# A change to a kernel

A Trainium2 kernel in Tile for eight cores. Each change is traced through the code before it is run; then its result is given, and at the end why.

## The inputs

From the reference program:

~~~python
D_MODEL = 1024
BATCH = 1
SEQ = 512
DEPTH = 2
GRID_W = 64
CTX_LEN = 256
HEAD_DIM = 64
NORM_EPS = 1e-6
NA_HEADS = 8
NA_WIN_ROWS = 8
NA_WIN_COLS = 16
NA_W = NA_HEADS * HEAD_DIM
SW_HEADS = 8
SW_KV_HEADS = 2
SW_WINDOW = 128
SW_BLOCK = 128
SW_QW = SW_HEADS * HEAD_DIM
SW_KVW = SW_KV_HEADS * HEAD_DIM
ROPE_THETA = 10000.0
ROPE_FREQS = HEAD_DIM // 4
CONV_WIDTH = 512
CONV_K = 3
D_FF = -(-8 * D_MODEL // (3 * 256)) * 256
N_BRANCHES = 3
IN_SPLITS = (NA_W, NA_W, NA_W, SW_QW, SW_KVW, SW_KVW, CONV_WIDTH, CONV_WIDTH, CONV_WIDTH, N_BRANCHES * D_MODEL)
N_IN = sum(IN_SPLITS)
kernel_name = "hybrid_dit_natten_swa_shortconv"
_drawn_inputs = setup_float32
def setup_float32(seed: int = 0) -> dict:
    key = jax.random.key(0)
    ks = jax.random.split(key, 20)
    f32 = jnp.float32
    def nrm(k, shape, scale):
        return jax.random.normal(k, shape, f32) * scale
    return {
        "x": nrm(ks[0], (BATCH, SEQ, D_MODEL), 1.0),
        "c": nrm(ks[1], (BATCH, D_MODEL), 1.0),
        "ctx": nrm(ks[2], (BATCH, CTX_LEN, D_MODEL), 1.0),
        "c_ctx": nrm(ks[3], (D_MODEL,), 1.0),
        "w_ada": nrm(ks[4], (DEPTH, D_MODEL, 6 * D_MODEL), 0.5 * D_MODEL ** -0.5),
        "b_ada": nrm(ks[5], (DEPTH, 6 * D_MODEL), 0.02),
        "norm1_g": 1.0 + nrm(ks[6], (DEPTH, D_MODEL), 0.02),
        "norm2_g": 1.0 + nrm(ks[7], (DEPTH, D_MODEL), 0.02),
        "w_in": nrm(ks[8], (DEPTH, D_MODEL, N_IN), D_MODEL ** -0.5),
        "b_gate": nrm(ks[9], (DEPTH, N_BRANCHES * D_MODEL), 0.02),
        "na_rpb": nrm(ks[10], (DEPTH, NA_HEADS, 2 * NA_WIN_ROWS - 1, 2 * NA_WIN_COLS - 1), 0.1),
        "sw_sink": nrm(ks[11], (DEPTH, SW_HEADS), 1.0),
        "conv_w": nrm(ks[12], (DEPTH, CONV_K, CONV_WIDTH), CONV_K ** -0.5),
        "w_br_a": nrm(ks[13], (DEPTH, NA_W, D_MODEL), NA_W ** -0.5),
        "w_br_b": nrm(ks[14], (DEPTH, SW_QW, D_MODEL), SW_QW ** -0.5),
        "w_br_c": nrm(ks[15], (DEPTH, CONV_WIDTH, D_MODEL), CONV_WIDTH ** -0.5),
        "w_o": nrm(ks[16], (DEPTH, D_MODEL, D_MODEL), D_MODEL ** -0.5),
        "w_ffn_up": nrm(ks[17], (DEPTH, D_MODEL, 2 * D_FF), D_MODEL ** -0.5),
        "w_ffn_down": nrm(ks[18], (DEPTH, D_FF, D_MODEL), D_FF ** -0.5),
        "final_norm_g": 1.0 + nrm(ks[19], (D_MODEL,), 0.02),
    }
def setup_float32(seed=0):
    import zlib
    import numpy as np
    out = dict(_drawn_inputs(seed))
    spreads = {}
    factors = {'norm1_g': 5.477,
     'norm2_g': 26.578,
     'b_gate': 8.0,
     'na_rpb': 64.0,
     'sw_sink': 8.0,
     'final_norm_g': 7.929}
    for name, (base, spread) in spreads.items():
        noise = np.random.default_rng([zlib.crc32(name.encode()), seed]).standard_normal(out[name].shape)
        drawn = base * np.exp(spread * noise) if base else spread * noise
        out[name] = __import__('jax').numpy.asarray(drawn.astype(out[name].dtype))
    for name, factor in factors.items():
        out[name] = (out[name] * factor).astype(out[name].dtype)
    return out
def setup_inputs():
    return {k: jnp.asarray(v).astype(jnp.bfloat16) for k, v in setup_float32(0).items()}
~~~

## The kernel

This version passes the check below. Parts that the changes do not touch are left out, as marked.

~~~python
from concourse import mybir
import concourse.bass as bass
import numpy as np
import ml_dtypes
ALU = mybir.AluOpType
ACTF = mybir.ActivationFunctionType
AXL = mybir.AxisListType
BF = mybir.dt.bfloat16
F32 = mybir.dt.float32
AX = ("core_a", "core_b", "hbm")
NEG = -1.0e30
def input_shard_spec():
    return {
        "na_rpb": (None, AX, None, None),
        "sw_sink": (None, AX),
        "conv_w": (None, None, AX),
    }
def _constants():
    ident = np.eye(128, dtype=np.float32)
    perm = np.zeros((128, 128), np.float32)
    for d in range(32):
        perm[64 + 32 + d, 64 + d] = -1.0
# ... lines 23 to 57 left out
def kernel(tc, ins, outs):
# ... lines 59 to 63 left out
    scr = nc.dram_tensor("rpb_pad", [2, 512], BF)
    toe = nc.dram_tensor("rpb_toe", [6, 16, 15, 32], BF)
    toe2 = nc.dram_tensor("rpb_rows", [6, 16, 8, 256], BF)
    from contextlib import ExitStack
    with ExitStack() as es:
# ... lines 69 to 75 left out
        def ps1(dt=F32):
            return pp.tile([128, 512] if dt == F32 else [128, 1024], dt, name="pb1", tag="pb1")
        def ps2():
            return pp2.tile([128, 1024], F32, name="pb2", tag="pb2")
        SYNC = mybir.DependencyInfo(mybir.DependencyClass.Sync, mybir.DependencyReason.DATA)
        def hold(dma, on):
            if on is not None:
                tc.add_manual_dep(dma.ins, on.ins.name, SYNC, reason="keep the DMA queues free for an exchange")
        flow = []
        def bulk(dma, on=None):
            hold(dma, on)
            if len(flow) >= 3:
                hold(dma, flow[-3])
            flow.append(dma)
        pid = nc.sync.partition_id()
        sy, ac = nc.sync, nc.scalar
        ksm = cp.tile([128, 384], BF, name="ksm")
        prc = cp.tile([16, 128], BF, name="prc")
        prm1 = cp.tile([128, 128], BF, name="prm1")
        prm2 = cp.tile([20, 128], BF, name="prm2")
        xall = wp.tile([128, 6, 1024], BF, name="xall", tag="wab")
        xin = [xall[:, i, :] for i in range(6)]
        epst = cp.tile([128, 1], F32, name="epst")
# ... lines 99 to 104 left out
        W = [dict(), dict()]
        def load_ada(l, part, on=None):
            wa = ins["w_ada"][l].rearrange("(k p) n -> p k n", p=128)
            if part == 0:
                t = wp.tile([128, 8, 256], BF, name="wadaA", tag="wadaA")
                bulk(sy.dma_start(out=t[:], in_=wa[:, :, 0:2048][:, :, bass.ds(pid * 256, 256)]), on)
            else:
                t = wp.tile([128, 8, 512], BF, name="wadaB", tag="wadaB")
                bulk(sy.dma_start(out=t[:], in_=wa[:, :, 2048:6144][:, :, bass.ds(pid * 512, 512)]), on)
            W[l]["ada%d" % part] = t
        def load_qkv(l, on=None):
            w = ins["w_in"][l].rearrange("(k p) n -> p k n", p=128)
            t = wp.tile([128, 8, 9, 64], BF, name="wqkv", tag="wqkv")
            def seg(i, lo, hi, off):
                (bulk if l else hold)(sy.dma_start(out=t[:, :, i, :], in_=w[:, :, lo:hi][:, :, bass.ds(off, 64)]), on)
            seg(0, 0, 512, pid * 64)
            seg(1, 1536, 2048, pid * 64)
# ... lines 122 to 129 left out
        def load_gate(l, on=None):
            w = ins["w_in"][l].rearrange("(k p) n -> p k n", p=128)
            t = wp.tile([128, 8, 3, 128], BF, name="wgate", tag="wgate")
            for j in range(3):
                bulk(sy.dma_start(out=t[:, :, j, :], in_=w[:, :, 3840 + 1024 * j:4864 + 1024 * j][:, :, bass.ds(pid * 128, 128)]), on)
            W[l]["gate"] = t
        def load_br(l, on=None):
            u = wp.tile([128, 8, 512], BF, name="wc", tag="wc")
            wc = ins["w_br_c"][l].rearrange("(r p) n -> p r n", p=64)
            bulk(sy.dma_start(out=u[0:64], in_=wc[:, :, 0:512]), on)
            bulk(sy.dma_start(out=u[64:128], in_=wc[:, :, 512:1024]), on)
            t = wp.tile([128, 8, 1024], BF, name="wab", tag="wab")
            wa = ins["w_br_a"][l].rearrange("(r p) n -> p r n", p=64)
            wb = ins["w_br_b"][l].rearrange("(r p) n -> p r n", p=64)
            for i in range(2):
                bulk(sy.dma_start(out=t[0:64, 4 * i:4 * i + 4], in_=wa[:, 4 * i:4 * i + 4]), on)
                bulk(sy.dma_start(out=t[64:128, 4 * i:4 * i + 4], in_=wb[:, 4 * i:4 * i + 4]), on)
            W[l]["ab"], W[l]["c"] = t, u
        def load_wo(l, on=None):
            t = wp.tile([128, 8, 1024], BF, name="wo", tag="wo")
            wv = ins["w_o"][l].rearrange("(k p) n -> p k n", p=128)
            for i in range(4):
                bulk(sy.dma_start(out=t[:, 2 * i:2 * i + 2], in_=wv[:, 2 * i:2 * i + 2]), on)
            W[l]["o"] = t
        def load_up(l, on=None):
            t = wp.tile([128, 8, 2, 352], BF, name="wup", tag="wup")
            wv = ins["w_ffn_up"][l].rearrange("(k p) n -> p k n", p=128)
            for i in range(2):
                bulk(sy.dma_start(out=t[:, :, i, :], in_=wv[:, :, 2816 * i:2816 * (i + 1)][:, :, bass.ds(pid * 352, 352)]), on)
            W[l]["up"] = t
        def load_down(l, on=None):
            t = wp.tile([128, 3, 1024], BF, name="wdn", tag="wdn")
            for j in range(3):
                n = 128 if j < 2 else 96
                bulk(sy.dma_start(out=t[0:n, j, :], in_=ins["w_ffn_down"][l][bass.ds(pid * 352 + 128 * j, n), :]), on)
            W[l]["down"] = t
        load_ada(0, 0)
        for i in range(4):
# ... lines 168 to 174 left out
        ones = cp.tile([128, 128], BF, name="ones")
        nc.vector.memset(ones[:], 1.0)
        prT = cp.tile([128, 164], F32, name="prT")
        PF, PBG, PCV, PC = 128, 136, 142, 148
# ... lines 179 to 181 left out
        dummy = cp.tile([1, 1], F32, name="dummy")
        def table(f):
            nc.scalar.activation(dummy[:], epst[0:1, 0:1], f)
        table(ACTF.Exp)
        cth = cp.tile([128, 16], F32, name="cth")
        nc.scalar.activation(cth[:], prT[:, PC:PC + 16], ACTF.Tanh, scale=0.5)
        csf = cp.tile([128, 16], F32, name="csf")
        nc.vector.scalar_tensor_tensor(out=csf[:], in0=cth[:], scalar=1.0, in1=prT[:, PC:PC + 16], op0=ALU.add, op1=ALU.mult)
        csb = cp.tile([128, 8, 2], BF, name="csb")
        nc.vector.tensor_scalar(out=csb[:].rearrange("p k v -> p v k"), in0=csf[:].rearrange("p (v k) -> p v k", v=2),
                                scalar1=0.5, scalar2=None, op0=ALU.mult)
        KNA = cp.tile([128, 768], BF, name="KNA")
        KSW = cp.tile([128, 768], BF, name="KSW")
        U = cp.tile([128, 772], BF, name="U")
        QSW = cp.tile([128, 768], BF, name="QSW")
# ... lines 197 to 202 left out
        def stream(nm, v, T):
            s = Stream()
            s.nm, s.v, s.T, s.N, s.c0, s.u0 = nm, v, T, 8 * T, (0, 512)[v], (1, 515)[v]
            s.H = cp.tile([128, 8, 8, T], BF, name="H" + nm)
            s.G = cp.tile([128, 8, 3, T], BF, name="G" + nm)
            s.C = cp.tile([128, 8, T], BF, name="C" + nm)
            s.AB = cp.tile([128, 8, T], BF, name="AB" + nm)
            s.np, s.mp = (4, 2) if v == 0 else (2, 4)
            s.DR = [cp.tile([128, 8, s.mp, T], BF, name="DR%s%d" % (nm, j)) for j in range(s.np)]
            s.xT = cp.tile([128, 8, T], F32, name="xT" + nm)
            s.H0 = s.H[:].rearrange("p r k t -> p (r k t)").rearrange("p (k n) -> p k n", k=8)
            return s
        X, C = stream("x", 0, 64), stream("c", 1, 32)
        X.pieces, C.pieces = ((0, 2), (2, 3), (5, 3)), ((0, 8),)
        def half(i):
            s = Stream()
            s.nm, s.v, s.T, s.N, s.np, s.mp, s.pieces = "cx"[i], 0, 32, 256, 2, 4, X.pieces
            sl = slice(32 * i, 32 * i + 32)
            s.H, s.xT = X.H[:, :, :, sl], X.xT[:, :, sl]
            s.DR = [X.DR[2 * i + j][:].rearrange("p r m t -> p (r m t)").rearrange("p (r m t) -> p r m t", r=8, m=4) for j in range(2)]
            return s
        HALF = [half(0), half(1)]
        mat = [cp.tile([128, 8, 4], F32, name="ma%d" % l) for l in range(2)]
        mbt = [cp.tile([128, 8, 8], F32, name="mb%d" % l) for l in range(2)]
        oall = X.H[:].rearrange("p r k t -> p (r k t)").rearrange("p (r n) -> p r n", r=8)
        shared = [t[:] for s in (X, C) for t in [s.H, s.G, s.C, s.AB] + s.DR] + [t[:] for t in mat + mbt]
        cc = es.enter_context(tc.collective(replica_groups=G8, shared_outs=shared, sems=48))
        semi = [0]
        def xchg(dst, src, **kw):
            sm = cc.sems[semi[0]]
            semi[0] += 1
            inc = cc.remote_dma_broadcast_einops(dst, src, remote_sem=sm, **kw)
            cc.wait_inc(sm, inc, acquire=[dst])
        MOD = [dict(), dict()]
        K = {}
        def bc(ap, n, t):
            return ap.to_broadcast([128, n, t])
        def ada_mm(l, part):
            nb = 2 if part == 0 else 4
            w = W[l]["ada%d" % part]
            ps = ps1()
            for mm in range(nb):
                for k in range(8):
                    nc.tensor.matmul(ps[:, 2 * mm:2 * mm + 2], lhsT=w[:, k, 128 * mm:128 * mm + 128], rhs=csb[:, k, :],
                                     start=(k == 0), stop=(k == 7))
            t = sp.tile([128, 2 * nb], F32, name="mods_s%d%d" % (l, part), bufs=1)
            nc.vector.tensor_copy(out=t[:], in_=ps[:, 0:2 * nb])
            xchg((mat if part == 0 else mbt)[l][:], t[:], repeat="R p f -> S p R f")
        def ada_fin(l, part):
            d = (mat if part == 0 else mbt)[l][:]
            n = 16 if part == 0 else 32
            md = cp.tile([128, n, 2], F32, name="mod%d_%d" % (l, part))
            c0 = 48 * l + 16 * part
            nc.vector.tensor_tensor(out=md[:], in0=d.rearrange("p r (m v) -> p (r m) v", v=2),
                                    in1=prT[:, c0:c0 + n].unsqueeze(2).to_broadcast([128, n, 2]), op=ALU.add)
            m = MOD[l]
            def scale(sc, goff, name):
                t = cp.tile([128, 8, 2], F32, name=name)
                nc.vector.scalar_tensor_tensor(out=t[:], in0=sc, scalar=1.0,
                                               in1=prT[:, goff:goff + 8].unsqueeze(2).to_broadcast([128, 8, 2]),
                                               op0=ALU.add, op1=ALU.mult)
                return t
            if part == 0:
                m["sh1"] = md[:, 0:8, :]
                m["s1"] = scale(md[:, 8:16, :], 96 + 8 * l, "s1_%d" % l)
            else:
                nc.vector.tensor_scalar(out=md[:, 0:8, :], in0=md[:, 0:8, :], scalar1=0.5, scalar2=None, op0=ALU.mult)
                m["g1"], m["sh2"], m["g2"] = md[:, 0:8, :], md[:, 8:16, :], md[:, 24:32, :]
                m["s2"] = scale(md[:, 16:24, :], 112 + 8 * l, "s2_%d" % l)
        ss0 = cp.tile([128, 6], F32, name="ss0")
        sd0 = cp.tile([128, 6], F32, name="sd0")
        rs0 = cp.tile([128, 6], F32, name="rs0")
        dg0 = cp.tile([128, 6, 128], BF, name="dg0")
        wps = ps1()
        def heat0(n):
            for _ in range(n):
                nc.tensor.matmul(wps[:, 0:384], lhsT=ident, rhs=ksm[:], start=True, stop=True)
        def sq(i):
            if i in (1, 3):
                j1 = tp.tile([128, 1024], BF, name="junk", tag="t1", bufs=1)
                nc.vector.scalar_tensor_tensor(out=j1[:], in0=xin[i], scalar=1.0, in1=xin[i], op0=ALU.mult, op1=ALU.mult,
                                               accum_out=ss0[:, i:i + 1])
            else:
                j2 = tp.tile([128, 1024], BF, name="junk2", tag="t2", bufs=1)
                nc.scalar.activation(j2[:], xin[i], ACTF.Square, accum_out=ss0[:, i:i + 1])
        def rs_diag(a, b):
            nc.scalar.activation(sd0[:, a:b], ss0[:, a:b], ACTF.Sqrt, scale=1.0 / 1024, bias=epst[:])
            nc.vector.reciprocal(rs0[:, a:b], sd0[:, a:b])
            for q in range(a, b):
                nc.vector.tensor_scalar(out=dg0[:, q, :], in0=ident, scalar1=rs0[:, q:q + 1], scalar2=None, op0=ALU.mult)
# ... lines 293 to 304 left out
        nc.vector.tensor_copy(out=prT[:, 0:128], in_=t_ps[:, 0:128])
        ada_fin(0, 0)
        def late_loads():
            scr_ap, toe_ap = scr[:, :], toe[:, :, :, :]
            offs = (0, -8, -16)
            xown = tp.tile([96, 1024], BF, name="xown", tag="xown", bufs=1)
            kbg = cp.tile([128, 768 + 256 + 1024], BF, name="kbg")
            zt = cp.tile([2, 512], BF, name="zt")
            sinkb = cp.tile([128, 2], BF, name="sinkb")
# ... lines 314 to 323 left out
            t = wp.tile([128, 8, 3, 128], BF, name="wgate", tag="wgate")
            W[0]["gate"] = t
            w = ins["w_in"][0].rearrange("(k p) n -> p k n", p=128)
            def gl(j):
                sy.dma_start(out=t[:, :, j, :], in_=w[:, :, 3840 + 1024 * j:4864 + 1024 * j][:, :, bass.ds(pid * 128, 128)])
# ... lines 329 to 331 left out
            def toe1(l):
                for i in range(3):
                    sy.dma_start(out=toe[3 * l + i].rearrange("i a j -> a i j"),
                                 in_=bass.AP(tensor=scr_ap.tensor, offset=l * 512 + 16 + 15 + offs[i], ap=[[31, 15], [-1, 16], [1, 32]]))
            def toe_2(l):
                for i in range(3):
                    idx = 3 * l + i
                    sy.dma_start(out=toe2[idx], in_=bass.AP(tensor=toe_ap.tensor, offset=idx * 7680 + 7 * 32, ap=[[480, 16], [-32, 8], [1, 256]]))
            def raw_(l):
                rr = []
                for i in range(3):
                    raw = tp.tile([128, 8, 32], BF, name="rpbraw%d%d" % (l, i), tag="rpbraw%d%d" % (l, i), bufs=1)
                    sy.dma_start(out=raw[:].rearrange("p k j -> p (k j)"), in_=toe2[3 * l + i].rearrange("c r j -> (c r) j"))
                    rr.append(raw)
                K["rr%d" % l] = rr
            toe1(0)
# ... lines 348 to 363 left out
        def nab_make(l):
            row = []
            for i in range(3):
                bt = cp.tile([128, 256], BF, name="nab%d" % i, tag="nab%d" % i)
                nc.gpsimd.tensor_tensor(
                    out=bt[:].rearrange("p (g c k) -> p g k c", g=4, k=8),
                    in0=K["rr%d" % l][i][:].rearrange("p k (g c) -> p g k c", g=4),
                    in1=K["mna"][i].rearrange("p (g c k) -> p g k c", g=4, k=8), op=ALU.add)
                row.append(bt)
            K["nab%d" % l] = row
        hbg = cp.tile([128, 6], F32, name="hbg")
        convd = cp.tile([128, 6, 128], BF, name="convd")
        def warm(n, rhs):
            p = ps1()
            w = rhs.shape[-1]
            for _ in range(n):
                nc.tensor.matmul(p[:, 0:w], lhsT=ident, rhs=rhs, start=True, stop=True)
        def add_gated(s, acc, a, n, gate):
            if isinstance(acc, list):
# ... lines 383 to 386 left out
            if n != 4 or s.T != 64:
                sl = slice(a, a + n)
                t = tp.tile([128, 8, s.T], F32, name="rt", tag="rt" + s.nm, bufs=1)
                nc.vector.tensor_tensor(out=t[:, sl], in0=acc[:, 0:n * s.T].rearrange("p (m t) -> p m t", m=n),
# ... lines 391 to 396 left out
        def resid(s, st, acc, a, n, gate, sc, vsq=False):
            T, sl = s.T, slice(a, a + n)
            if a == 0:
                st["xs"] = tp.tile([128, 8, T], BF, name="xsq", tag="xsq" + s.nm, bufs=1)
                st["xn"] = tp.tile([128, 8, T], F32, name="xn", tag="xn" + s.nm, bufs=1)
            add_gated(s, acc, a, n, gate)
            if vsq:
                nc.vector.tensor_tensor(out=st["xs"][:, sl], in0=s.xT[:, sl], in1=s.xT[:, sl], op=ALU.mult)
            else:
                nc.scalar.activation(st["xs"][:, sl], s.xT[:, sl], ACTF.Square)
            if a + n == 8:
# ... lines 408 to 410 left out
        def stat_mm(s, st, a, n):
            if a == 0:
                st["ss"] = ps1()
            for k in range(a, a + n):
                nc.tensor.matmul(st["ss"][:, 0:s.T], lhsT=ones[:], rhs=st["xs"][:, k, :], start=(k == 0), stop=(k == 7))
        def rstd(s, st, exp=True):
            T = s.T
            sd = sp.tile([128, T], F32, name="sd", tag="sd" + s.nm, bufs=1)
            nc.scalar.activation(sd[:], st["ss"][:, 0:T], ACTF.Sqrt, scale=1.0 / 1024, bias=epst[:])
            if exp:
                table(ACTF.Exp)
            rs = sp.tile([128, T], F32, name="rs", tag="rs" + s.nm, bufs=1)
            nc.vector.reciprocal(rs[:], sd[:])
            return rs
        def norm_mod(s, st, sh, keep=0, exp=True):
            T = s.T
            rs = rstd(s, st, exp)
            h = tp.tile([128, 8, T], BF, name="hs", tag="hs" + s.nm, bufs=1)
            for a, n in s.pieces:
                sl = slice(a, a + n)
                nc.vector.tensor_tensor(out=st["xn"][:, sl], in0=st["xn"][:, sl], in1=rs[:].unsqueeze(1).to_broadcast([128, n, T]), op=ALU.mult)
                nc.vector.tensor_tensor(out=h[:, sl], in0=st["xn"][:, sl], in1=bc(sh[:, sl, s.v:s.v + 1], n, T), op=ALU.add)
                xchg(s.H[:, :, sl, :], h[:, sl, :], repeat="R p k t -> S p R k t")
                if keep:
                    warm(keep, h[:, sl, :].rearrange("p k t -> p (k t)"))
        def attend(units, fillers, spread):
            live = [dict() for _ in units]
            def stage0(i):
                live[i]["S"] = ps2()
                units[i]["qk"](live[i]["S"])
            def stage1(i):
                u, d = units[i], live[i]
                n = u["n"]
                negm = sp.tile([128, 1], F32, name="negm", tag="negm")
                nc.vector.reduce_max(negm[:], d["S"][:, 0:n], axis=AXL.X, negate=True)
                d["P"] = tp.tile([128, 641], BF, name="P", tag="P")
                d["rsum"] = sp.tile([128, 1], F32, name="rsum", tag="rsum")
                nc.scalar.activation(d["P"][:, 0:n], d["S"][:, 0:n], ACTF.Exp, bias=negm[:], accum_out=d["rsum"][:])
            def stage1c(i):
                u, d = units[i], live[i]
                nk = len(u["v"])
                rinv = sp.tile([128, 1], F32, name="rinv", tag="rinv")
                nc.vector.reciprocal(rinv[:], d["rsum"][:])
                nc.vector.tensor_scalar(out=d["P"][:, 0:128 * nk], in0=d["P"][:, 0:128 * nk], scalar1=rinv[:], scalar2=None, op0=ALU.mult)
            def stage2(i):
                u, d = units[i], live[i]
                nk = len(u["v"])
                d["pt"] = ps1(BF)
                for j in range(nk):
                    nc.tensor.transpose(d["pt"][:, 128 * j:128 * j + 128], d["P"][:, 128 * j:128 * j + 128], ident)
            def stage2c(i):
                u, d = units[i], live[i]
                nk = len(u["v"])
                pt = d["pt"]
                d["PT"] = tp.tile([128, 640], BF, name="PT", tag="PT")
                if u["sw"]:
                    nc.scalar.copy(d["PT"][:, 0:nk * 128], pt[:, 0:nk * 128])
                else:
                    nc.vector.tensor_copy(out=d["PT"][:, 0:nk * 128], in_=pt[:, 0:nk * 128])
            def stage3(i):
                u, d = units[i], live[i]
                d["o"] = o = ps1()
                nk = len(u["v"])
                for j, vc in enumerate(u["v"]):
                    nc.tensor.matmul(o[:, 0:128], lhsT=vc, rhs=d["PT"][:, 128 * j:128 * j + 128], start=(j == 0), stop=(j == nk - 1))
# ... lines 476 to 498 left out
        def layer(l):
            L = Layer()
            L.m, L.l = MOD[l], l
            L.buf = {}
            return L
        def rhs(L, s, k, H=None):
            if L.l == 0 and H is None:
                return s.H0[:, k, :]
            return s.H[:, :, k, :]
        def proj(L, s, w_ap):
            p = ps1()
            for k in range(8):
                L.last = nc.tensor.matmul(p[:, 0:s.N], lhsT=w_ap(k), rhs=rhs(L, s, k), start=(k == 0), stop=(k == 7))
            return p
        def to_gm(dst):
            return dst.rearrange("p (g c r) -> p r g c", g=8, r=8)
        def from_nat(src):
            return src.rearrange("p (r g c) -> p r g c", g=8, r=8)
        def tiles_qkv(L):
            L.QNA = tp.tile([128, 768], BF, name="QNA", tag="QNA", bufs=1)
            L.VTN = tp.tile([128, 768], BF, name="VTN", tag="VTN", bufs=1)
            L.VTS = tp.tile([128, 512], BF, name="VTS", tag="VTS", bufs=1)
            L.V = tp.tile([128, 13, 128], BF, name="V", tag="V", bufs=1)
            L.rawq = tp.tile([128, 512], BF, name="raw", tag="raw")
            L.rawk = tp.tile([128, 512], BF, name="raw", tag="raw")
        def ev_q(L, p):
            nc.scalar.mul(L.rawq[:], p, 0.125)
            nc.scalar.mul(to_gm(L.QNA[:, 0:512]), from_nat(p), 0.125)
        def ev_k(L, p):
            nc.vector.tensor_copy(out=L.rawk[:], in_=p)
            nc.vector.tensor_copy(out=to_gm(KNA[0:64, 0:512]), in_=from_nat(p[0:64]))
        def ev_v(L, p):
            nc.scalar.copy(to_gm(L.VTN[:, 0:512]), from_nat(p))
            nc.scalar.copy(L.VTS[:], p)
        def ev_kc(L, p):
            nc.scalar.copy(KNA[0:64, 512:768], p[0:64, 0:256])
            nc.scalar.copy(KSW[64:128, 512:768], p[64:128, 0:256])
        def ev_vc(L, p):
            nc.scalar.copy(L.VTN[:, 512:768], p[:, 0:256])
        def rope(raw, dst):
            pr = ps1()
            nc.tensor.matmul(pr[:], lhsT=perm, rhs=raw[:], start=True, stop=True)
            t1 = tp.tile([128, 512], F32, name="t1", tag="t1", bufs=1)
            nc.gpsimd.tensor_tensor(out=t1[64:128], in0=raw[64:128], in1=K["c"][64:128], op=ALU.mult)
            t2 = tp.tile([128, 512], F32, name="t2", tag="t2", bufs=1)
            nc.vector.tensor_tensor(out=t2[64:128], in0=pr[64:128], in1=K["s"][64:128], op=ALU.mult)
            nc.vector.tensor_tensor(out=dst[64:128, 0:512], in0=t1[64:128], in1=t2[64:128], op=ALU.add)
        def v_tokens(L, part):
            V, VTN, VTS = L.V, L.VTN, L.VTS
            lo, hi = ((0, 7), (7, 11), (11, 13))[part]
            srcs = [VTN[:, 64 * s:64 * s + 128] for s in range(7)] + [VTS[:, 128 * n:128 * n + 128] for n in range(4)] + \
                   [VTN[:, 512 + 128 * j:640 + 128 * j] for j in range(2)]
            vp = ps1(BF)
            for i in range(lo, hi):
                nc.tensor.transpose(vp[:, 128 * (i - lo):128 * (i - lo) + 128], srcs[i], ident)
            ov = V[:, lo:hi, :].rearrange("p a b -> p (a b)")
            (nc.vector.tensor_copy if part == 1 else nc.scalar.copy)(ov, vp[:, 0:128 * (hi - lo)])
        def q_ctx(L, p):
            nc.scalar.mul(L.QNA[:, 512:768], p[:, 0:256], 0.125)
            nc.scalar.mul(QSW[:, 512:768], p[:, 0:256], 0.125)
        def conv1(L, s):
            N = s.N
            p3 = proj(L, s, lambda k: W[L.l]["qkv"][:, k, 384:512])
            cxs = tp.tile([128, N], BF, name="cxs", tag="cxs" + s.nm, bufs=1)
            cgs = tp.tile([128, N], BF, name="cgs", tag="cgs" + s.nm, bufs=1)
            nc.scalar.copy(cxs[64:128, :], p3[0:64, 0:N])
            nc.scalar.copy(cgs[64:128, :], p3[64:128, 0:N])
            L.buf["conv" + s.nm] = (cxs, cgs)
        def conv2(L, s):
            conv2_out(L, s, proj(L, s, lambda k: W[L.l]["qkv"][:, k, 448:576]))
        def conv2_out(L, s, p4):
            N, u0 = s.N, s.u0
            cxs, cgs = L.buf["conv" + s.nm]
            nc.scalar.copy(cgs[0:64, :], p4[0:64, 0:N])
            nc.vector.tensor_tensor(out=U[64:128, u0:u0 + N], in0=p4[64:128, 0:N], in1=cxs[64:128, :], op=ALU.mult)
        def halves(L, s, w_ap, done):
            b = []
            def part(k0):
                if k0 == 0:
                    b.append(ps1())
                for k in range(k0, k0 + 4):
                    nc.tensor.matmul(b[0][:, 0:s.N], lhsT=w_ap(k), rhs=rhs(L, s, k), start=(k == 0), stop=(k == 7))
                if k0:
                    done(b[0])
            return [lambda: part(0), lambda: part(4)]
        def conv2_parts(L, s):
            return halves(L, s, lambda k: W[L.l]["qkv"][:, k, 448:576], lambda p: conv2_out(L, s, p))
        def gate_parts(L, s, j):
            return halves(L, s, lambda k: W[L.l]["gate"][:, k, j, :], lambda p: gate_out(L, s, j, p))
        def conv3(L, s):
            N, u0 = s.N, s.u0
            cgs = L.buf["conv" + s.nm][1]
            y = ps1()
            for j in range(3):
                nc.tensor.matmul(y[:, 0:N], lhsT=convd[:, 3 * L.l + j, :], rhs=U[:, u0 - 1 + j:u0 - 1 + j + N],
                                 start=(j == 0), stop=(j == 2))
            cs = tp.tile([128, 8, s.T], BF, name="cs", tag="cs" + s.nm, bufs=1)
            nc.vector.tensor_tensor(out=cs[:].rearrange("p s t -> p (s t)"), in0=y[:, 0:N], in1=cgs[:], op=ALU.mult)
            xchg(s.C[:], cs[:], rearrange="R p S t -> S p R t")
        def gate(L, s, j):
            gate_out(L, s, j, proj(L, s, lambda k: W[L.l]["gate"][:, k, j, :]))
        def gate_out(L, s, j, p):
            if j == 0:
                L.buf["g" + s.nm] = tp.tile([128, 8, 3, s.T], BF, name="gs", tag="gs" + s.nm, bufs=1)
            g = L.buf["g" + s.nm]
            nc.scalar.activation(g[:, :, j, :], p[:, 0:s.N].rearrange("p (s t) -> p s t", s=8), ACTF.Tanh,
                                 scale=0.5, bias=hbg[:, 3 * L.l + j:3 * L.l + j + 1])
            if j == 2:
                xchg(s.G[:], g[:], rearrange="R p S j t -> S p R j t")
        def units_x(L):
            l, V = L.l, L.V
            ab = L.buf["abx"] = tp.tile([128, 8, 64], BF, name="ab_s", tag="absx", bufs=1)
            nab = K["nab%d" % l]
            units = []
            starts = [0, 1, 3, 4]
            for b in range(4):
                def qk(S, b=b):
                    s0 = starts[b]
                    q = L.QNA[:, 128 * b:128 * b + 128]
                    nc.tensor.matmul(S[:, 0:256], lhsT=q, rhs=KNA[:, 64 * s0:64 * s0 + 256], start=True, stop=False)
                    nc.tensor.matmul(S[:, 0:256], lhsT=ident, rhs=nab[(0, 1, 1, 2)[b]][:], start=False, stop=True)
                    nc.tensor.matmul(S[:, 256:512], lhsT=q, rhs=KNA[:, 512:768], start=True, stop=True)
                def out(o, b=b):
                    nc.vector.tensor_copy(
                        out=ab[0:64, :, 16 * b:16 * b + 16].rearrange("p r (g c) -> p g r c", g=2),
                        in_=o[0:64, 0:128].rearrange("p (g c r) -> p g r c", g=2, r=8))
                s0 = starts[b]
                na_u = dict(qk=qk, n=512, v=[V[:, s0, :], V[:, s0 + 2, :], V[:, 11, :], V[:, 12, :]], out=out, sw=False)
                n = b
                blocks = [x for x in (n - 1, n, n + 1) if 0 <= x < 4]
                kk = 256 + 128 * len(blocks)
                def qk2(S, n=n, blocks=blocks, kk=kk):
                    q = QSW[:, 128 * n:128 * n + 128]
                    nc.tensor.matmul(S[:, 0:256], lhsT=q, rhs=KSW[:, 512:768], start=True, stop=True)
                    for i, kb in enumerate(blocks):
                        r = S[:, 256 + 128 * i:384 + 128 * i]
                        nc.tensor.matmul(r, lhsT=q, rhs=KSW[:, 128 * kb:128 * kb + 128], start=True, stop=(kb == n))
                        if kb != n:
                            nc.tensor.matmul(r, lhsT=ident, rhs=K["mprev"] if kb < n else K["mnext"], start=False, stop=True)
                    nc.tensor.matmul(S[:, kk:kk + 1], lhsT=ident, rhs=K["sink"][:, l:l + 1], start=True, stop=True)
                def out2(o, n=n):
                    nc.scalar.copy(ab[64:128, 2 * n:2 * n + 2, :].rearrange("p s t -> p (s t)"), o[64:128, 0:128])
                sw_u = dict(qk=qk2, n=kk + 1, v=[V[:, 11, :], V[:, 12, :]] + [V[:, 7 + kb, :] for kb in blocks], out=out2, sw=True)
                units += [sw_u, na_u]
            return units
        def units_c(L):
            V = L.V
            ab = L.buf["abc"] = tp.tile([128, 8, 32], BF, name="ab_c", tag="absc", bufs=1)
            units = []
            for n in range(2):
                def qk(S, n=n):
                    nc.tensor.matmul(S[:, 0:256], lhsT=L.QNA[:, 512 + 128 * n:640 + 128 * n], rhs=KNA[:, 512:768], start=True, stop=True)
                def out(o, n=n):
                    nc.vector.tensor_copy(out=ab[0:64, 4 * n:4 * n + 4, :].rearrange("p s t -> p (s t)"), in_=o[0:64, 0:128])
                def qk2(S, n=n):
                    nc.tensor.matmul(S[:, 0:256], lhsT=QSW[:, 512 + 128 * n:640 + 128 * n], rhs=KSW[:, 512:768], start=True, stop=True)
                    nc.tensor.matmul(S[:, 256:257], lhsT=ident, rhs=K["sink"][:, 0:1], start=True, stop=True)
                def out2(o, n=n):
                    nc.scalar.copy(ab[64:128, 4 * n:4 * n + 4, :].rearrange("p s t -> p (s t)"), o[64:128, 0:128])
# ... lines 658 to 660 left out
        def send_ab(L, s):
            xchg(s.AB[:], L.buf["ab" + s.nm][:], rearrange="R p S t -> S p R t")
        def merge_c(L, s):
            T = s.T
            Wc = W[L.l]["c"]
            C0, C1 = ps1(), ps1()
            for mi in range(4):
                for R in range(8):
                    nc.tensor.matmul(C0[:, mi * T:mi * T + T], lhsT=Wc[0:64, R, 128 * mi:128 * mi + 128], rhs=s.C[0:64, R, :],
                                     start=(R == 0), stop=(R == 7))
                    nc.tensor.matmul(C1[:, mi * T:mi * T + T], lhsT=Wc[64:128, R, 128 * mi:128 * mi + 128], rhs=s.C[64:128, R, :],
                                     start=(R == 0), stop=(R == 7))
            L.buf["t" + s.nm] = tp.tile([128, 8, T], F32, name="mtc", tag="mtc" + s.nm, bufs=1)
            L.buf["C" + s.nm] = (C0, C1)
            for g in range(2):
                gate_c(L, s, g)
        def gate_c(L, s, g):
            T = s.T
            t, (C0, C1) = L.buf["t" + s.nm], L.buf["C" + s.nm]
            nc.vector.scalar_tensor_tensor(out=t[:, 4 * g:4 * g + 4], in0=s.G[:, 4 * g:4 * g + 4, 2, :], scalar=1.0,
                                           in1=(C0, C1)[g][:, 0:4 * T].rearrange("p (m t) -> p m t", m=4), op0=ALU.add, op1=ALU.mult)
        def merge_ab(L, s, a, n):
            T = s.T
            Wab = W[L.l]["ab"]
            if a == 0:
                L.buf["mg" + s.nm] = tp.tile([128, 8, T], BF, name="mg", tag="mg" + s.nm, bufs=1)
            mg, tcs = L.buf["mg" + s.nm], L.buf["t" + s.nm]
            AB = ps2()
            A, B = AB[:, 0:512], AB[:, 512:1024]
            for mi in range(n):
                cm = (a + mi) * 128
                for R in range(8):
# ... lines 693 to 695 left out
                    nc.tensor.matmul(B[:, mi * T:mi * T + T], lhsT=Wab[64:128, R, cm:cm + 128], rhs=s.AB[64:128, R, :],
                                     start=(R == 0), stop=(R == 7))
            sl = slice(a, a + n)
            t = []
            for j, src in ((0, A), (1, B)):
                t.append(tp.tile([128, n, T], F32, name="mt%d" % j, tag="mt%d" % j + s.nm, bufs=1))
# ... lines 702 to 705 left out
        def wo_x(L, half, out):
            mg, Wo, T = L.buf["mgx"], W[L.l]["o"], 64
            def mm(p, m, lo, hi):
                for k in range(lo, hi):
                    nc.tensor.matmul(p, lhsT=Wo[:, k, 128 * m:128 * m + 128], rhs=mg[:, k, :], start=(k == 0), stop=(k == 7))
            if half == 0:
# ... lines 712 to 714 left out
                for m in range(6):
                    mm(out[m], m, 0, 4)
            else:
                for m in range(6):
                    mm(out[m], m, 4, 8)
                t = ps2()
                for m in (6, 7):
                    out.append(t[:, (m - 6) * T:(m - 6) * T + T])
                    mm(out[m], m, 0, 8)
        def wo_c(L, s):
            mg, Wo, T = L.buf["mg" + s.nm], W[L.l]["o"], 32
            acc = ps1()
            for mi in range(8):
                for k in range(8):
                    nc.tensor.matmul(acc[:, mi * T:mi * T + T], lhsT=Wo[:, k, 128 * mi:128 * mi + 128], rhs=mg[:, k, :],
                                     start=(k == 0), stop=(k == 7))
            return acc
        def up(L, s, *js):
            Wu, N = W[L.l]["up"], s.N
            acc = []
            for j in js:
                acc += [(ps1(), j, 0), (ps1(), j, 1)]
            for a, n in s.pieces if len(js) > 1 else ((0, 8),):
                for ps, j, i in acc:
                    mw = 128 if j < 2 else 96
                    for k in range(a, a + n):
                        L.up_mm = nc.tensor.matmul(ps[0:mw, 0:N], lhsT=Wu[:, k, i, 128 * j:128 * j + mw], rhs=s.H[:, :, k, :],
                                                   start=(k == 0), stop=(k == 7))
            for x, j in enumerate(js):
                up_out(L, s, j, acc[2 * x][0], acc[2 * x + 1][0])
        def up_out(L, s, j, pg, pu):
            if j == 0:
                L.buf["at" + s.nm] = tp.tile([128, 3, s.N], BF, name="actt", tag="actt" + s.nm, bufs=1)
            at, N = L.buf["at" + s.nm], s.N
            mw = 128 if j < 2 else 96
            th = tp.tile([128, 512], F32, name="th", tag="t%d" % (1 + j % 2), bufs=1)
            nc.scalar.activation(th[0:mw, 0:N], pg[0:mw, 0:N], ACTF.Tanh, scale=0.5)
            nc.vector.scalar_tensor_tensor(out=th[0:mw, 0:N], in0=th[0:mw, 0:N], scalar=1.0, in1=pg[0:mw, 0:N],
                                           op0=ALU.add, op1=ALU.mult)
            nc.vector.scalar_tensor_tensor(out=at[0:mw, j, :], in0=th[0:mw, 0:N], scalar=0.5,
                                           in1=pu[0:mw, 0:N], op0=ALU.mult, op1=ALU.mult)
        def up_parts(L, s, j):
            acc = []
            def mm(i):
                acc.append(ps1())
                mw = 128 if j < 2 else 96
                for k in range(8):
                    L.up_mm = nc.tensor.matmul(acc[-1][0:mw, 0:s.N], lhsT=W[L.l]["up"][:, k, i, 128 * j:128 * j + mw], rhs=s.H[:, :, k, :],
                                               start=(k == 0), stop=(k == 7))
            return [lambda: mm(0), lambda: mm(1), lambda: up_out(L, s, j, acc[0], acc[1])]
        def down(L, s, mm, act=False):
            T, N, mp = s.T, s.N, s.mp
            at, wd = L.buf["at" + s.nm], W[L.l]["down"]
            if mm % mp == 0:
                L.buf["ds" + s.nm] = tp.tile([128, 8, mp, T], BF, name="dss", tag="dss" + s.nm)
            ds_ = L.buf["ds" + s.nm]
            acc = ps1()
            for j in range(3):
                mw = 128 if j < 2 else 96
                nc.tensor.matmul(acc[:, 0:N], lhsT=wd[0:mw, j, 128 * mm:128 * mm + 128], rhs=at[0:mw, j, :],
                                 start=(j == 0), stop=(j == 2))
            o, i = ds_[:, :, mm % mp, :], acc[:, 0:N].rearrange("p (s t) -> p s t", s=8)
            if mm % 2 or act:
                nc.scalar.copy(o, i)
            else:
                nc.vector.tensor_copy(out=o, in_=i)
            if mm % mp == mp - 1:
                xchg(s.DR[mm // mp][:], ds_[:], rearrange="R p S m t -> S p R m t")
        def sums(L, s, pc, sacc):
            T, mp = s.T, s.mp
            per = 4 if s.v == 0 else 8
            if (pc * mp) % per == 0:
                sacc.append(ps2())
            o = (pc * mp % per) * T
            for R in range(8):
                nc.tensor.matmul(sacc[-1][:, o:o + mp * T], lhsT=ident, rhs=s.DR[pc][:, R], start=(R == 0), stop=(R == 7))
        L = layer(0)
# ... lines 792 to 795 left out
        def q_k(k):
            nc.tensor.matmul(pq[:, 0:512], lhsT=wq[:, k, 0:128], rhs=X.H0[:, k, :], start=(k == 0), stop=(k == 7))
        def c_k(k):
            tcx = ps1()
            for i in range(2):
                nc.tensor.matmul(tcx[:, 128 * i:128 * i + 128], lhsT=xin[4 + i][:, 128 * k:128 * k + 128], rhs=dg0[:, 4 + i, :], start=True, stop=True)
            nc.scalar.activation(C.H0[:, k, :], tcx[:, 0:256], ACTF.Identity, scale=m0["s1"][:, k, 1:2], bias=m0["sh1"][:, k, 1:2])
        for k in range(8):
            tx = ps1()
            for i in range(4):
                nc.tensor.matmul(tx[:, 128 * i:128 * i + 128], lhsT=xin[i][:, 128 * k:128 * k + 128], rhs=dg0[:, i, :], start=True, stop=True)
            if k in (3, 6):
                nc.scalar.activation(X.H0[:, k, :], tx[:, 0:512], ACTF.Identity, scale=m0["s1"][:, k, 0:1], bias=m0["sh1"][:, k, 0:1])
            else:
                nc.vector.tensor_scalar(out=X.H0[:, k, :], in0=tx[:, 0:512], scalar1=m0["s1"][:, k, 0:1],
                                        scalar2=m0["sh1"][:, k, 0:1], op0=ALU.mult, op1=ALU.add)
# ... lines 812 to 822 left out
        ev_q(L, pq[:, 0:512])
        ev_k(L, proj(L, X, lambda k: wq[:, k, 128:256]))
        p = proj(L, X, lambda k: wq[:, k, 256:384])
        rope(L.rawq, QSW)
        ev_v(L, p)
        p = proj(L, C, lambda k: wq[:, k, 128:256])
        rope(L.rawk, KSW)
        ev_kc(L, p)
# ... lines 831 to 833 left out
        nc.vector.tensor_scalar(out=hbg[:], in0=prT[:, PBG:PBG + 6], scalar1=0.5, scalar2=None, op0=ALU.mult)
        ev_vc(L, proj(L, C, lambda k: wq[:, k, 256:384]))
        q_ctx_p = proj(L, C, lambda k: wq[:, k, 0:128])
        table(ACTF.Exp)
        nab_make(0)
        q_ctx(L, q_ctx_p)
        v_tokens(L, 2)
        v_tokens(L, 0)
        v_tokens(L, 1)
        conv1(L, X)
        for i in range(3):
            nc.gpsimd.tensor_scalar(out=convd[:, i, :], in0=sel, scalar1=prT[:, PCV + i:PCV + i + 1], scalar2=None, op0=ALU.mult)
        u = units_x(L)
        u = [u[0], u[2], u[1], u[4], u[3], u[6], u[5], u[7]]
        attend(u, conv2_parts(L, X) + [lambda: conv3(L, X)] + gate_parts(L, X, 0) + gate_parts(L, X, 1) +
               [lambda: ada_mm(0, 1)] + gate_parts(L, X, 2), 8)
        send_ab(L, X)
        for i in range(3, 6):
            nc.gpsimd.tensor_scalar(out=convd[:, i, :], in0=sel, scalar1=prT[:, PCV + i:PCV + i + 1], scalar2=None, op0=ALU.mult)
        t_ps = ps1(BF)
        for k in range(8):
            nc.tensor.transpose(t_ps[:, 96 * k:96 * k + 96], K["xown"][:, 128 * k:128 * k + 128], ident[0:96, 0:96])
        tv = t_ps[:, 0:768].rearrange("p (k t) -> p k t", k=8)
        nc.scalar.copy(X.xT[:], tv[:, :, 0:64])
        nc.scalar.copy(C.xT[:], tv[:, :, 64:96])
        merge_c(L, X)
        conv1(L, C)
        ada_fin(0, 1)
        m = MOD[0]
        merge_ab(L, X, 0, 4)
# ... lines 864 to 872 left out
        for g in range(2):
            resid(X, st, accs, 4 * g, 4, m["g1"], m["s2"][:, :, 0:1])
        conv3(L, C)
        stat_mm(X, st, 0, 4)
        stat_mm(X, st, 4, 4)
        norm_mod(X, st, m["sh2"])
        u0, u1, u2 = [up_parts(L, X, j) for j in range(3)]
        def u0_end():
            u0[1]()
            u0[2]()
        def gates_c():
            for j in range(3):
                gate(L, C, j)
            warm(3, K["c"])
        def u0_start():
            u0[0]()
            load_ada(1, 1, L.up_mm)
            load_qkv(1)
            load_gate(1)
        attend(units_c(L), [gates_c, lambda: ada_mm(1, 0), u0_start, u0_end, u1[0]], 6)
        send_ab(L, C)
        for f in u1[1:] + u2:
# ... lines 895 to 897 left out
        merge_ab(L, C, 0, 8)
        down(L, X, 0, act=True)
        down(L, X, 1)
        acc = wo_c(L, C)
        st = {}
        resid(C, st, acc, 0, 8, m["g1"], m["s2"][:, :, 1:2])
        for mm in range(2, 4):
            down(L, X, mm, act=True)
        stat_mm(C, st, 0, 8)
        norm_mod(C, st, m["sh2"])
        sx = []
        for mm in range(4, 8):
            down(L, X, mm)
        sums(L, X, 0, sx)
        ada_mm(1, 1)
        sums(L, X, 1, sx)
        ada_fin(1, 0)
        m1 = MOD[1]
        v0, v1, v2 = [up_parts(L, C, j) for j in range(3)]
# ... lines 917 to 922 left out
        st = {}
        resid(X, st, sx[0], 0, 4, m["g2"], m1["s1"][:, :, 0:1])
        v1[0]()
        stat_mm(X, st, 0, 4)
        resid(X, st, sx[1], 4, 4, m["g2"], m1["s1"][:, :, 0:1])
        stat_mm(X, st, 4, 4)
        norm_mod(X, st, m1["sh1"])
        for f in v1[1:] + v2:
            f()
        ada_fin(1, 1)
        for mm in range(8):
            down(L, C, mm)
        L0 = L
        L = layer(1)
        tiles_qkv(L)
        wq = W[1]["qkv"]
        nab_make(1)
        pq, pk = ps1(), ps1()
        for a, n in X.pieces:
# ... lines 942 to 951 left out
        resid(C, st, sc_[0], 0, 8, MOD[0]["g2"], m1["s1"][:, :, 1:2])
        p = proj(L, X, lambda k: wq[:, k, 256:384])
        stat_mm(C, st, 0, 8)
        norm_mod(C, st, m1["sh1"])
        ev_v(L, p)
        conv1(L, X)
        rope(L.rawq, QSW)
        rope(L.rawk, KSW)
        v_tokens(L, 0)
        v_tokens(L, 1)
        ev_kc(L, proj(L, C, lambda k: wq[:, k, 128:256]))
        load_br(1, L.last)
        load_wo(1)
        ev_vc(L, proj(L, C, lambda k: wq[:, k, 256:384]))
        v_tokens(L, 2)
        m = m1
        u = units_x(L)
        u = [u[0], u[2], u[1], u[4], u[3], u[6], u[5], u[7]]
        attend(u, conv2_parts(L, X) + [lambda: conv3(L, X)] + gate_parts(L, X, 0) + gate_parts(L, X, 1) + gate_parts(L, X, 2), 8)
        send_ab(L, X)
        warm(2, K["c"])
        merge_c(L, X)
        merge_ab(L, X, 0, 4)
        load_up(1, L.ab_mm)
        load_down(1)
        merge_ab(L, X, 4, 4)
        table(ACTF.Sqrt)
        st, accs = {}, []
        wo_x(L, 0, accs)
        wo_x(L, 1, accs)
        for g in range(2):
            resid(X, st, accs, 4 * g, 4, m["g1"], m["s2"][:, :, 0:1])
            stat_mm(X, st, 4 * g, 4)
        warm(10, K["c"])
        norm_mod(X, st, m["sh2"], exp=False)
        warm(8, K["c"])
        A, B = HALF
        for s in HALF:
            up(L, s, 0, 1)
            up(L, s, 2)
        table(ACTF.Sqrt)
        fg = prT[:, PF:PF + 8].unsqueeze(2)
        ov = outs[0][0].rearrange("(r h p) n -> h p r n", p=32, h=2)
        def resid2(s, acc):
            st = {}
            for g in range(2):
                sums(L, s, g, acc)
                resid(s, st, acc[g], 4 * g, 4, m["g2"], fg, vsq=True)
            return st
        def end2(i, s, st, mid=lambda: None):
            stat_mm(s, st, 0, 8)
            rs = rstd(s, st, False)
            yb = tp.tile([128, 8, 32], BF, name="yb", tag="hs" + s.nm, bufs=1)
            nc.vector.tensor_tensor(out=yb[:], in0=st["xn"][:], in1=rs[:].unsqueeze(1).to_broadcast([128, 8, 32]), op=ALU.mult)
            mid()
            os_ = tp.tile([128, 512], BF, name="os", tag="os%d" % i, bufs=1)
            for g in range(2):
                op = ps1(BF)
                for k in range(4):
                    nc.tensor.transpose(op[0:32, 128 * k:128 * k + 128], yb[:, 4 * g + k, :], ident)
                po = slice(64 * i + 32 * g, 64 * i + 32 * g + 32)
                if g and i:
                    nc.vector.tensor_copy(out=os_[po, :], in_=op[0:32, 0:512])
                else:
                    nc.scalar.copy(os_[po, :], op[0:32, 0:512])
                xchg(oall[po], os_[po, :], repeat="R p f -> S p R f")
                nc.sync.dma_start(out=ov[i][:, :, 512 * g:512 * g + 512], in_=oall[po])
        sA, sB = [], []
        for mm in range(8):
            down(L, A, mm)
        for mm in range(8):
            down(L, B, mm, act=True)
        stA, stB = resid2(A, sA), []
        end2(0, A, stA, lambda: stB.append(resid2(B, sB)))
        end2(1, B, stB[0])
~~~

## The check

Each version is built for the chip and then run in the instruction-level simulator with its race detector on. The run must end, and the outputs must be finite and agree with the reference within bounds. A version can fail by a data race, a semaphore race, a deadlock, NaN or inf, wrong values, a read of memory that it has not written, or a refusal by the build. The simulator fills memory that was never written with NaN and refuses most reads of bytes that still belong to an earlier tile. Tile gives a tile its slot at its first write; tiles of one tag take their slots in the order in which the code first writes them, while other ready work may be reordered; a deadlock over slots is found when the kernel is built.

## Change 1, to the kernel above

~~~diff
--- before.py
+++ after.py
@@ -845,7 +845,8 @@
             nc.gpsimd.tensor_scalar(out=convd[:, i, :], in0=sel, scalar1=prT[:, PCV + i:PCV + i + 1], scalar2=None, op0=ALU.mult)
         u = units_x(L)
         u = [u[0], u[2], u[1], u[4], u[3], u[6], u[5], u[7]]
-        attend(u, conv2_parts(L, X) + [lambda: conv3(L, X)] + gate_parts(L, X, 0) + gate_parts(L, X, 1) +
+        g1 = gate_parts(L, X, 1)
+        attend(u, gate_parts(L, X, 0) + conv2_parts(L, X) + g1[:1] + [lambda: conv3(L, X)] + g1[1:] +
                [lambda: ada_mm(0, 1)] + gate_parts(L, X, 2), 8)
         send_ab(L, X)
         for i in range(3, 6):
@@ -929,7 +930,6 @@
         norm_mod(X, st, m1["sh1"])
         for f in v1[1:] + v2:
             f()
-        ada_fin(1, 1)
         for mm in range(8):
             down(L, C, mm)
         L0 = L
@@ -964,10 +964,12 @@
         load_wo(1)
         ev_vc(L, proj(L, C, lambda k: wq[:, k, 256:384]))
         v_tokens(L, 2)
+        ada_fin(1, 1)
         m = m1
         u = units_x(L)
         u = [u[0], u[2], u[1], u[4], u[3], u[6], u[5], u[7]]
-        attend(u, conv2_parts(L, X) + [lambda: conv3(L, X)] + gate_parts(L, X, 0) + gate_parts(L, X, 1) + gate_parts(L, X, 2), 8)
+        g1 = gate_parts(L, X, 1)
+        attend(u, gate_parts(L, X, 0) + conv2_parts(L, X) + g1[:1] + [lambda: conv3(L, X)] + g1[1:] + gate_parts(L, X, 2), 8)
         send_ab(L, X)
         warm(2, K["c"])
         merge_c(L, X)
@@ -986,9 +988,12 @@
         norm_mod(X, st, m["sh2"], exp=False)
         warm(8, K["c"])
         A, B = HALF
-        for s in HALF:
-            up(L, s, 0, 1)
-            up(L, s, 2)
+        up(L, A, 0, 1)
+        up(L, A, 2)
+        up(L, B, 0, 1)
+        for mm in range(8):
+            down(L, A, mm)
+        up(L, B, 2)
         table(ACTF.Sqrt)
         fg = prT[:, PF:PF + 8].unsqueeze(2)
         ov = outs[0][0].rearrange("(r h p) n -> h p r n", p=32, h=2)
@@ -1010,17 +1015,16 @@
                 for k in range(4):
                     nc.tensor.transpose(op[0:32, 128 * k:128 * k + 128], yb[:, 4 * g + k, :], ident)
                 po = slice(64 * i + 32 * g, 64 * i + 32 * g + 32)
-                if g and i:
+                if g or i == 0:
                     nc.vector.tensor_copy(out=os_[po, :], in_=op[0:32, 0:512])
                 else:
                     nc.scalar.copy(os_[po, :], op[0:32, 0:512])
                 xchg(oall[po], os_[po, :], repeat="R p f -> S p R f")
                 nc.sync.dma_start(out=ov[i][:, :, 512 * g:512 * g + 512], in_=oall[po])
-        sA, sB = [], []
-        for mm in range(8):
-            down(L, A, mm)
-        for mm in range(8):
-            down(L, B, mm, act=True)
-        stA, stB = resid2(A, sA), []
-        end2(0, A, stA, lambda: stB.append(resid2(B, sB)))
-        end2(1, B, stB[0])
+        def down_b(*mms):
+            for mm in mms:
+                down(L, B, mm, act=True)
+        stA = resid2(A, [])
+        down_b(0, 1, 2, 3)
+        end2(0, A, stA, lambda: down_b(4, 5, 6, 7))
+        end2(1, B, resid2(B, []))
~~~

### Trace

1. The diff, hunk by hunk.
 - (a) Layer 0 filler list: gate 0 halves now precede conv2, and gate 1's first half sits between conv2 and `conv3`. Touches tag `pb1`, `U` and `gsx`.
 - (b) `ada_fin(1, 1)` leaves its old place. Touches `mbt[1]`, `mod1_1`, `s2_1`.
 - (c) `ada_fin(1, 1)` is placed before layer 1's `m = m1`, and layer 1's fillers are reordered as in (a).
 - (d) All eight `down(L, A, mm)` move ahead of `up(L, B, 2)`. Touches `X.H`, `actt`, `dssc`, `X.DR[0..1]`, `t1`.
 - (e) The evacuation engine for `os_` at i=0, g=0 becomes VectorE.
 - (f) B's downs are split: four after `resid2(A, [])`, four as `mid` of the first `end2`. `resid2(B, [])` now follows that `end2`.

2. Fillers, (a) and (c): does `conv3` still follow its producers? `conv2_out` writes `U[64:128, u0:u0+N]` and `cgs[0:64]` in the second conv2 half. That is filler 4 of the new list; g1[0] is filler 5 and `conv3` filler 6. `conv1(L, X)` runs before `attend`. `gs` is created at j == 0 in `gate_out`; gate 0's second half is filler 2, ahead of gates 1 and 2, so the name exists. Each producer precedes its reader.

3. Can g1[0] hold a `pb1` bank into a slot cycle? Its matmuls k=0..3 open a group in its own bank with `start=(k == 0)`, and k=4..7 come two fillers later. `conv3`'s `y` is another live tile, so its start flag clears bits in a different bank. The pool depth and the body of `attend` are left out. What prints shows one extra tile, `y`, inside the open interval. It is freed by the multiply into `cs`, which does not need g1's second half. The free-pool allocation therefore has no visible cycle.

4. Exchange numbering: `semi[0]` steps once per `xchg`, and every core traces the same program, so numbers agree across cores. No exchange is added: A still sends DR twice, B twice, `end2` four times. Each semaphore has one user.

5. `ada_fin(1, 1)`, (b) and (c): who reads `m1["g1"]`, `["s2"]`, `["sh2"]`, `["g2"]` before the new place? The printed code between uses `MOD[0]["g2"]`, which is layer 0's, and `m1["s1"]` and `m1["sh1"]`, which belong to part 0. Lines 942 to 951 are left out. The first printed part 1 reader is the residual after `wo_x(L, 1, accs)`, later than the move. `mbt[1]` was filled by `ada_mm(1, 1)` in layer 0 and has its own buffer. Nothing printed reads early.

6. Local tiles in (d). `HALF` names are "c" and "x", so A's activations are `atc` and B's `atx`, on different tags. `up(L, B, 0, 1)` writes `atx[:, 0:2]`; `up(L, B, 2)` then fills `at[0:96, 2, :]`. B's first `down` is in `down_b`, later still, so rows 0:96 at j=2 are written before use. `th` for j=2 uses tag t1 with one buffer and is released by each preceding `up_out`. `down(L, A, 0)` allocates [128, 8, 4, 32] at mm=0 and again at mm=4, and sends `DR[0]` at mm=3 and `DR[1]` at mm=7. Locally sound.

7. Evacuation (e): a VectorE copy from `op[0:32, 0:512]` in PSUM to `os_[0:32]` in SBUF. PSUM reads of bf16 are allowed to VectorE, and i=1, g=1 already had this form. `os_` is one tile with disjoint partition ranges. Legal.

8. Last stage, (f): `resid2(A, [])` makes two `ps2` tiles and reads `X.DR[0]` and `X.DR[1]`. `down_b(0, 1, 2, 3)` uses tag `dssx` and sends `X.DR[2]`; `mid` sends `X.DR[3]`. B's sums come after the first `end2`, when A's accumulators have been read. A's sums wait only for A's sends, all traced earlier on every core, so no core waits for a later send.

9. Remaining question for (d): `oall = X.H[:].rearrange(...)` makes the output buffer the same bytes as `X.H`. `end2(0, ...)` sends `xchg(oall[po], ...)` with po = 0:32, then 32:64, across all 8×1024 elements of the row. B's operand is `X.H[:, :, :, 32:64]`, all 128 partitions. So a peer's first output write lands in partitions 0:32 of the bytes that `up(L, B, 2)` reads through `rhs=s.H[:, :, k, :]`. What orders the two across cores?

10. Before the change: core r sends its output after `resid2(A)`, which consumes every core's A partials. On core p, all of `up(L, B, ...)` stood ahead of `down(L, A, ...)` on TensorE, and the Trainium skill states that matmuls start and complete in program order. Arrival of p's A partials therefore meant p had finished reading `X.H`. A second link was `mid`, which ran B's sums ahead of A's transposes, and those need p's full B activations.

11. After the change: p's order is `up(B, 0, 1)`, `down(A, 0..7)`, `up(B, 2)`. A's last partial leaves p at mm=7, before k=0 of `up(B, 2)` need have run. Core r's chain is DR A, `sums`, `resid`, `stat_mm`, `rstd`, `yb`, transpose, `os_`, send. Ahead of its transposes r now runs only its own `down_b(4..7)`, which reads r's `atx`. The new `mid` sends B's partials without consuming p's. B's sums, the consumer carrying proof that `up(B, 2)` ended on p, now follow the first `end2`.

12. Could another printed line close it? The wait in `xchg` with `acquire=[dst]` is p's local wait for arrivals; making it follow p's reads does not hold r's DMA. The semaphore passed as `remote_sem` counts arrivals at p; no signal from p back to r is printed. If the library held a send until the receiver is ready, or if r's waits for `X.DR[2]` and `X.DR[3]` sat on the queue that issues the output send, the gap would close. Neither is visible, and the Trainium skill does not say how this helper behaves.

13. Do other shared buffers depend on an unseen handshake? Layer 1's `norm_mod` rewrites `X.H` only after sums of all X partials, which need every `up`. `X.G`, `X.C` and `X.AB` are resent after a later full exchange. So the printed kernel orders its rewrites by data, and this is the one place where that chain is cut.

14. Weighing: fillers, moved `ada_fin`, tags and evacuation close on printed lines. Remaining is the remote write of `oall[0:32]` against a slower peer's TensorE reads of `X.H` in `up(L, B, 2)`. Its timing distance is long, so values would probably stay right, but a race detector judges order. The forecast is a data race, with real doubt because the exchange helper's internals are unseen.

Verdict before the run: it fails with a data race (chance of passing: 40 in 100).

### Result

The version failed with a data race.

~~~text
concourse.bass_interp.WorkerRaceCondition: Worker process crashed during simulation: 1 (exit code 1), 3 (exit code 1), 4 (exit code 1), 5 (exit code 1), 7 (exit code 1)
Worker 1 raised bass_rust.RaceCondition: Multi-core race on Hx_170: prior op issued by core 0, current op issued by core 3 (detected on core 0)
WRITE(Hx_170) without proper synchronization with prior op READ(Hx_170) which is core 0 PE instruction #3612, but this WRITE is only synchronized with core 0 PE instructions through #3594.
Prior Instruction I-3019 :  PE Matmult wait:S[Activation_88]>=146 out=[dt.float32@pb1_3010_set:[[512, 96], [1, 256]]] in=[dt.bfloat16@Hx_170_set+32:[[4096, 128], [512, 8], [1, 32]], dt.bfloat16@wup_2642_set+608:[[5632, 128], [1, 96]]] start_tensor_calc=True stop_tensor_calc=False tile_size=(128, 128) tile_position=(0, 0) ldweights=False  layer=timed_kernel
Current Instruction I-3130 :  PL RemoteDMABroadcastHostgenTriggerAnt wait:S[DVE_88]>=273 out=[dt.bfloat16@Hx_170_set:[[4096, 32], [1, 4096]]] in=[dt.bfloat16@os_3123_set:[[512, 32], [1, 512]]] contiguous_bytes=1024 remote_sem=135 remote_sem_name=collective_34_88 local_sem_update=SyncUpdate(sync_type='semaphore', id=164, ant_name='DMAHOSTGEN3_88', update_mode='sem-add-imm', update_value=16, update_reg=None) src_stride_d=0 src_stride_i=262144 src_stride_j=0 dst_stride_s=1024 dst_stride_i=262144 dst_stride_j=0 dim_i=32 dim_j=1 dst_shared=False cce=0 cce_dtype=0 replica_group_size=8 port_peer_only [cut]
Prior Instruction Traceback:
File "kernel.py", line 996, in kernel
up(L, B, 2)
File "kernel.py", line 741, in up
L.up_mm = nc.tensor.matmul(ps[0:mw, 0:N], lhsT=Wu[:, k, i, 128 * j:128 * j + mw], rhs=s.H[:, :, k, :],
Current Instruction Traceback:
File "kernel.py", line 1029, in kernel
~~~

## Trying a fix

Steps 9 to 11 found it: core 3's output broadcast writes `Hx_170` on core 0, ordered through PE #3594, while #3612 reads it in `up(L, B, 2)`. A's last partials must carry that proof, so `up(L, B, 2)` belongs before the second four `down(L, A, mm)`.

~~~diff
--- before.py
+++ after.py
@@ -992,7 +992,9 @@
         up(L, A, 2)
         up(L, B, 0, 1)
-        for mm in range(8):
+        for mm in range(4):
             down(L, A, mm)
         up(L, B, 2)
+        for mm in range(4, 8):
+            down(L, A, mm)
         table(ACTF.Sqrt)
         fg = prT[:, PF:PF + 8].unsqueeze(2)
~~~

`X.DR[1]` now leaves each core after the TensorE reads of `X.H` in `up(L, B, 2)`, and every output broadcast needs that buffer from all cores through `sums`, `rstd` and `yb`. `X.DR[0]` still leaves early, and B's downs stay split. Tile counts and exchange order are unchanged. The risks are a matmul reordered past the last `down`, or a race that the first one hid; both look small. Chance of passing: 88 in 100.

The patched version passed the check.

The run confirms that `up(L, B, 2)` ahead of A's last four downs satisfies the check; it was not run on a chip. The patch cures the fault and gives up those four downs' head start. "every output broadcast needs that buffer" through `sums`, `rstd` and `yb` holds only for the i=0 outputs: the data of the i=1 outputs comes from `X.DR[2]` and `X.DR[3]`. Nor "must" A's partials carry the proof: consuming B's before the first output would too. No hunk was tested alone.

## Why change 1 failed

A remote write is safe only after every receiver's reads of those bytes. The sender's `cc.wait_inc` makes its own later accesses of the destination wait, but it does not hold the write for a peer's reads; the proof has to come from something, data or a signal, that the peer sends after reading and that the writer's send waits for, directly or through other cores. Before the change A's partials carried it, since every `up(L, B, ...)` stood ahead of them on TensorE.

On a chip a core running far behind its peers could lose the rows before reading them, but the chain to the write is long and no run shows harm, so likely only the checker objects.

The trace in hindsight. Steps 9 to 11 decided it: the alias of `oall` and `X.H`, the old TensorE order, and the broken chain. The run of the patched version agrees.

Step 9 is false in one number: `X.H` has 8×8×64 elements in a partition, so a row of `oall` is 8×512 = 4096 elements, as `[1, 4096]` in the message shows, and not 8×1024. The overlap it argues from stands. Step 11's "only" is too narrow: `down_b(0, 1, 2, 3)` also runs ahead of the transposes, and like `down_b(4, 5, 6, 7)` it consumes nothing of a peer's B partials. Step 13's account of layer 1's `norm_mod` holds for the one with `m1["sh1"]`; the later one with `m["sh2"]` follows the full exchanges of `X.G` and `X.AB` instead, which leave each core after its earlier reads of `X.H`. Steps 1 (e) and 7 are incomplete: `if g or i == 0` also moves the i=0, g=1 copy to VectorE, which is as legal as the other.

Step 12's doubts are settled: neither the helper nor the sending queue holds the write for a peer's reads. Steps 3 and 5 rested partly on left-out lines, the body of `attend` and lines 942 to 951.

To carry over. When a block of reads is moved behind the send that used to prove them finished, check whether a peer's later remote write lands in the same bytes, including through a `rearrange` view such as `oall`, and if it does, whether that write still waits for something sent after the reads.
